# A change to a kernel

A Trainium2 kernel in Tile. Each change is traced through the code before it is run; then its result is given, and at the end why.

## The inputs

From the reference program:

~~~python
D_MODEL = 1024
BATCH = 1
SEQ = 1024
DEPTH = 2
GRID_W = 64
CTX_LEN = 256
HEAD_DIM = 64
N_Q_HEADS = 16
N_KV_HEADS = 4
Q_PER_KV = N_Q_HEADS // N_KV_HEADS
D_ATTN = N_Q_HEADS * HEAD_DIM
D_KV = N_KV_HEADS * HEAD_DIM
D_LRU = D_MODEL
LRU_BLOCKS = 16
LRU_BLOCK = D_LRU // LRU_BLOCKS
CONV_W = 4
CONV_PAD_LEFT = 2
LRU_C = 8.0
ROPE_THETA = 10000.0
Q_BLOCK = 128
EPS = 1e-6
D_IN = 2 * D_ATTN + 2 * D_KV + 2 * D_LRU + 2 * D_MODEL
kernel_name = "hybrid_gqa_rglru_dit_trunk"
_drawn_inputs = setup_inputs
def setup_inputs(seed: int = 0) -> dict:
    key = jax.random.key(seed)
    ks = jax.random.split(key, 20)
    def nrm(k, shape, s):
        return jax.random.normal(k, shape, jnp.float32) * s
    a0 = jax.random.uniform(ks[14], (DEPTH, 2, D_LRU), jnp.float32, minval=0.9, maxval=0.999)
    return {
        "x": nrm(ks[0], (BATCH, SEQ, D_MODEL), 1.0),
        "c": nrm(ks[1], (BATCH, D_MODEL), 1.0),
        "ctx": nrm(ks[2], (BATCH, CTX_LEN, D_MODEL), 1.0),
        "c_ctx": nrm(ks[3], (D_MODEL,), 1.0),
        "norm_g": 1.0 + nrm(ks[4], (DEPTH, D_MODEL), 0.05),
        "w_mod": nrm(ks[5], (DEPTH, D_MODEL, 3 * D_MODEL), 0.5 * D_MODEL ** -0.5),
        "b_mod": nrm(ks[6], (DEPTH, 3 * D_MODEL), 0.01),
        "w_in": nrm(ks[7], (DEPTH, D_MODEL, D_IN), D_MODEL ** -0.5),
        "q_norm_g": 1.0 + nrm(ks[8], (DEPTH, HEAD_DIM), 0.05),
        "k_norm_g": 1.0 + nrm(ks[9], (DEPTH, HEAD_DIM), 0.05),
        "conv_w": nrm(ks[10], (DEPTH, CONV_W, D_LRU), CONV_W ** -0.5),
        "conv_b": nrm(ks[11], (DEPTH, D_LRU), 0.01),
        "lru_gate_w": nrm(ks[12], (DEPTH, 2, 2, LRU_BLOCKS, LRU_BLOCK, LRU_BLOCK), LRU_BLOCK ** -0.5),
        "lru_gate_b": nrm(ks[13], (DEPTH, 2, 2, D_LRU), 0.01),
        "lru_lambda": jnp.log(a0) - jnp.log1p(-a0),
        "w_a_out": nrm(ks[15], (DEPTH, D_ATTN, D_MODEL), D_ATTN ** -0.5),
        "w_b_out": nrm(ks[16], (DEPTH, D_LRU, D_MODEL), D_LRU ** -0.5),
        "w_out": nrm(ks[17], (DEPTH, D_MODEL, D_MODEL), D_MODEL ** -0.5),
    }
def setup_inputs(seed=0):
    import zlib
    import numpy as np
    out = dict(_drawn_inputs(seed))
    spreads = {}
    factors = {'ctx': 6.576,
     'c_ctx': 3.161,
     'norm_g': 3.872,
     'b_mod': 5.01,
     'q_norm_g': 8.0,
     'k_norm_g': 8.0,
     'conv_b': 8.0,
     'lru_gate_b': 8.0}
    for name, (base, spread) in spreads.items():
        noise = np.random.default_rng([zlib.crc32(name.encode()), seed]).standard_normal(out[name].shape)
        drawn = base * np.exp(spread * noise) if base else spread * noise
        out[name] = __import__('jax').numpy.asarray(drawn.astype(out[name].dtype))
    for name, factor in factors.items():
        out[name] = (out[name] * factor).astype(out[name].dtype)
    return out
~~~

## The kernel

This version passes the check below. Parts that the changes do not touch are left out, as marked.

~~~python
import heapq
from contextlib import ExitStack
import numpy as np
import concourse.bass as bass
import concourse.tile as tile
from concourse import mybir
from concourse._compat import with_exitstack
import concourse._compat as _compat
def _warn_once_fixed(msg, *args, **kwargs):
    pass
_compat.warn_once_per_call_stack = _warn_once_fixed
_compat.log.warn_once_per_call_stack = _warn_once_fixed
try:
    import concourse.bass as _b
    _b.log.warn_once_per_call_stack = _warn_once_fixed
except Exception:
    pass
F32 = mybir.dt.float32
F32R = mybir.dt.float32r
AF = mybir.ActivationFunctionType
OP = mybir.AluOpType
AX = mybir.AxisListType
PSUM = bass.MemoryType.PSUM
DRAM = bass.MemoryType.DRAM
D = 1024
SEQ = 1024
CTX = 256
TOK = SEQ + CTX
DEPTH = 2
KT = 8
EPS = 1e-6
Q0, K0, V0, GA0, U0, GB0, GMA0, GMB0 = 0, 8, 10, 12, 20, 28, 36, 44
CH = {"L0": (256, 512), "L1": (768, 512), "C": (0, 256)}
PC = {}
_n = 0
for _name, _w in (("norm_g", 8), ("b_mod", 24), ("qg", 1), ("kg", 1), ("conv_w", 32),
                  ("conv_b", 8), ("gate_b", 32), ("lam", 16)):
    PC[_name] = (_n, _n + _w)
    _n += _w
PW = _n
def r32(ap):
    return ap.bitcast(F32)
class Timeline:
    def __init__(self):
        self.now, self.n, self.heap = 0.0, 0, []
    def at(self, delay, fn):
        self.n += 1
        heapq.heappush(self.heap, (self.now + delay, self.n, fn))
    def pump(self):
        while self.heap and self.heap[0][0] <= self.now:
            heapq.heappop(self.heap)[2]()
    def fill(self, gen):
        for _ in gen:
            self.pump()
    def drain(self):
        while self.heap:
            self.now = max(self.now, self.heap[0][0])
            heapq.heappop(self.heap)[2]()
@with_exitstack
def trunk_kernel(ctx: ExitStack, tc: tile.TileContext, xT, cc, par, wmod, win, wgate, wo,
                 rope_c, rope_s, selt_in, out):
    nc = tc.nc
    V, S, G, DMA = nc.vector, nc.scalar, nc.gpsimd, nc.sync
    ctx.enter_context(tc.manual_schedule(engines={mybir.EngineType.PE}))
    tl = Timeline()
    const = ctx.enter_context(tc.tile_pool(name="const", bufs=1))
    wpool = ctx.enter_context(tc.tile_pool(name="wts", bufs=2))
    hpool = ctx.enter_context(tc.tile_pool(name="hid", bufs=1))
    ring = ctx.enter_context(tc.tile_pool(name="ring", bufs=1))
    psum = ctx.enter_context(tc.tile_pool(name="psum", bufs=1, space=PSUM))
    dram = ctx.enter_context(tc.tile_pool(name="scratch", bufs=1, space=DRAM))
    def ptile(tag, name):
        bufs = {"g": 2, "s1": 2, "s2": 2, "av": 1, "x": 1}[tag]
        return psum.tile([128, 512], F32, name=name, tag=tag, bufs=bufs)
    banks = {"order": ["g"], "i": 0}
    def use_banks(*tags):
        banks["order"], banks["i"] = tags, 0
    def gbank(name):
        banks["i"] += 1
        return ptile(banks["order"][banks["i"] % len(banks["order"])], name)
    def mix(name):
        return ring.tile([128, 1286], F32, name=name, tag="mix", bufs=4)
    def sm(name, dt=F32):
        return ring.tile([128, 512], dt, name=name, tag="sm", bufs=3)
    def mm(o, a, b, start, stop):
        n = 1
        for d in b.shape[1:]:
            n *= d
        if b.dtype == F32R:
            tl.now += 0.216 * n / 512
        else:
            tl.now += max(0.21, 0.858 * n / 512)
        nc.tensor.matmul(o, a, b, start=start, stop=stop)
    def tr(o, a):
        tl.now += 0.109
        nc.tensor.transpose(o, a, ident)
    par_sb = const.tile([128, DEPTH, PW], F32, name="par")
    DMA.dma_start(par_sb, par)
    cc_sb = const.tile([128, KT, 2], F32, name="cc")
    DMA.dma_start(cc_sb, cc)
    sel = const.tile([128, 2], F32, name="sel")
# ... lines 102 to 104 left out
    ones = const.tile([128, 1], F32, name="ones")
    V.memset(ones, 1.0)
    hs_f = sm("hsf")
    V.memset(hs_f[:, 0:256], 0.0)
    V.memset(hs_f[:, 0:64], 1.0)
    V.memset(hs_f[:, 192:256], 1.0)
    half_sel = const.tile([128, 2, 128], F32R, name="halfsel")
    V.tensor_copy(half_sel, hs_f[:, 0:256].rearrange("p (a b) -> p a b", a=2))
    ident = const.tile([128, 128], F32, name="ident")
# ... lines 114 to 116 left out
    def p(l, name, i=0, n=1):
        a = PC[name][0] + i
        return par_sb[:, l, a:a + n]
    cs = const.tile([128, KT, 2], F32, name="cs")
    ct = const.tile([128, KT, 2], F32, name="ct")
    S.activation(ct, cc_sb, AF.Tanh, scale=0.5)
    V.scalar_tensor_tensor(cs, ct, 1.0, cc_sb, op0=OP.add, op1=OP.mult)
    V.tensor_scalar(cs, cs, 0.5, None, op0=OP.mult)
    sp4, hgb, gq8 = {}, {}, {}
    for l in range(DEPTH):
        lam = p(l, "lam", 0, 16)
        t = const.tile([128, 6, 16], F32, name="spt", tag="spt")
        V.tensor_scalar(t[:, 1], lam, -1.0, None, op0=OP.mult)
        V.tensor_max(t[:, 0], lam, t[:, 1])
        S.activation(t[:, 1], t[:, 0], AF.Exp, scale=-1.0)
        V.tensor_scalar(t[:, 2], t[:, 1], 2.0, None, op0=OP.add)
        V.reciprocal(t[:, 3], t[:, 2])
        V.tensor_mul(t[:, 2], t[:, 1], t[:, 3])
        V.tensor_mul(t[:, 3], t[:, 2], t[:, 2])
        V.tensor_scalar(t[:, 4], t[:, 3], 1.0 / 17.0, 1.0 / 15.0, op0=OP.mult, op1=OP.add)
        for n in (13, 11, 9, 7, 5, 3, 1):
            V.tensor_mul(t[:, 4], t[:, 4], t[:, 3])
            V.tensor_scalar(t[:, 4], t[:, 4], 1.0 / n, None, op0=OP.add)
        V.scalar_tensor_tensor(t[:, 4], t[:, 4], 2.0, t[:, 2], op0=OP.mult, op1=OP.mult)
        V.tensor_scalar(t[:, 5], lam, -1.0, 0.0, op0=OP.mult, op1=OP.max)
        V.tensor_add(t[:, 4], t[:, 4], t[:, 5])
        sp = const.tile([128, 2, 16], F32, name=f"sp{l}")
# ... lines 144 to 146 left out
        hb = const.tile([128, 32], F32, name=f"hgb{l}")
        V.tensor_scalar(hb, p(l, "gate_b", 0, 32), 0.5, None, op0=OP.mult)
        hgb[l] = hb
        gq8[l] = const.tile([128, 1], F32, name=f"gq8{l}")
        V.tensor_scalar(gq8[l], p(l, "qg"), 0.125, None, op0=OP.mult)
    def split(dst_hi, dst_lo, src, hi_eng="v", lo_eng="v"):
        if hi_eng == "v":
            V.tensor_copy(dst_hi, src)
        elif hi_eng == "g":
            G.tensor_scalar(dst_hi, src, 1.0, 0.0, op0=OP.mult, op1=OP.add)
        else:
            S.activation(dst_hi, src, AF.Copy)
        (V if lo_eng == "v" else G).tensor_sub(dst_lo, src, r32(dst_hi))
    def gm_order(l):
        rest = [o + t for t in range(8) for o in (GMB0, GMA0)]
        order, last = rest[:1], rest.pop()
        rest = rest[1:]
        for i in range(22):
            t = max(0, int((i - 1) / 2.44 + 0.49))
            if round(2.44 * t + 1) == i and t < 8:
                order.append(GA0 + t)
            else:
                order.append(rest.pop(0))
        assert not rest and len(order) == 23
        return order + [last]
    seq = []
    for l in range(DEPTH):
# ... lines 174 to 181 left out
    def w_load(i):
        if i < len(seq) and i not in raws:
            raws[i] = wpool.tile([128, KT, 128], F32, name="wraw", tag="wraw", bufs=1)
            DMA.dma_start(raws[i].rearrange("p k n -> p (k n)"), seq[i])
    def w_split(i):
        if i < len(seq) and i not in ready:
            w_load(i)
            hi = wpool.tile([128, KT, 128], F32R, name="whi", tag="whi")
            lo = wpool.tile([128, KT, 128], F32R, name="wlo", tag="wlo")
            split(hi, lo, raws[i], "g", "v")
            ready[i] = hi, lo
    def w_next():
        i = pos[0]
        pos[0] += 1
        w_split(i)
        return i, ready[i]
    def w_ahead(i):
        w_split(i + 1)
        tl.at(3.5, lambda: w_load(i + 2))
    def gemm(ps, w, h, n):
        hi, lo = w
        xh, xl = h
        for k in range(KT):
            mm(ps[:, :n], hi[:, k], xh[:, k, :n], k == 0, False)
            mm(ps[:, :n], hi[:, k], xl[:, k, :n], False, False)
            mm(ps[:, :n], lo[:, k], xh[:, k, :n], False, k == KT - 1)
            yield
    def gemm_tile(h, chs, evac):
        i, w = w_next()
        w_ahead(i)
        for c in chs:
            ps = gbank("gps")
            yield from gemm(ps, w, h[c], CH[c][1])
            evac(c, ps)
    mods = {}
    def modulation(l, blocks, wtile):
        if l not in mods:
            mods[l] = [const.tile([128, 24, 2], F32, name=f"m{l}"), None, None]
        m = mods[l][0]
        for b in blocks:
            ps = ptile("av", "modps")
            for k in range(KT):
                wm = wtile()
                DMA.dma_start(wm, wmod[l, k * 128:(k + 1) * 128, b * 512:(b + 1) * 512])
                mm(ps[0:2], cs[:, k], wm, k == 0, k == KT - 1)
                yield
            row = sm("mrow")
            S.activation(row[0:2], ps[0:2], AF.Copy)
            for _ in range(4):
                yield
            pt = ptile("x", "modpt")
            for j in range(4):
                tl.now += 0.109
                nc.tensor.transpose(pt[:, 2 * j:2 * j + 2], row[0:2, j * 128:(j + 1) * 128], ident[0:2, 0:2])
            V.tensor_add(m[:, 4 * b:4 * b + 4], pt[:, 0:8].rearrange("p (j s) -> p j s", s=2),
                         p(l, "b_mod", 4 * b, 4)[:, :, None].to_broadcast([128, 4, 2]))
            if b == 3:
                a = mods[l][1] = const.tile([128, 8, 2], F32, name=f"ma{l}")
                V.scalar_tensor_tensor(a, m[:, 8:16], 1.0,
                                       p(l, "norm_g", 0, 8)[:, :, None].to_broadcast([128, 8, 2]),
                                       op0=OP.add, op1=OP.mult)
            if b == 5:
                gt = mods[l][2] = const.tile([128, 8, 2], F32, name=f"mg{l}")
                V.tensor_scalar(gt, m[:, 16:24], 0.5, None, op0=OP.mult)
    HS = {"L0": ("h0", "h1"), "L1": ("h2", "h3"), "C": ("c0", "c1")}
    H = {}
    def htile(tag, n):
        return hpool.tile([128, KT, n], F32R, name=tag, tag=tag, bufs=1)
    sqa = {}
    def sq_add(work, c, j, x):
        n = CH[c][1]
        if j == 0:
            sqa[c] = hpool.tile([128, 512], F32, name="sqa", tag=HS[c][0], bufs=1)
            S.activation(sqa[c][:, :n], x, AF.Square)
        else:
            sq = sm("sq")
            S.activation(sq[:, :n], x, AF.Square)
            V.tensor_add(sqa[c][:, :n], sqa[c][:, :n], sq[:, :n])
    def rsqrt_small(ss, scale, t):
        V.tensor_scalar(t[:, 1], ss, scale, EPS, op0=OP.mult, op1=OP.add)
        S.activation(t[:, 2], t[:, 1], AF.Sqrt)
        V.reciprocal(t[:, 3], t[:, 2])
        V.tensor_mul(t[:, 2], t[:, 3], t[:, 3])
        V.scalar_tensor_tensor(t[:, 2], t[:, 2], -0.5, t[:, 1], op0=OP.mult, op1=OP.mult)
        V.scalar_tensor_tensor(t[:, 0], t[:, 2], 1.5, t[:, 3], op0=OP.add, op1=OP.mult)
    def norm_chunk(l, c, xs, gap):
# ... lines 268 to 271 left out
        def sums():
            box["ss"] = ptile("av", "ssn")
            for j in range(nt):
                mm(box["ss"][:, j:j + 1], sqa[c][:, j * 128:(j + 1) * 128], ones, True, True)
            t = const.tile([128, 4, 4], F32, name="rst", tag="rst", bufs=2)
            rsqrt_small(box["ss"][:, :nt], 1.0 / D, t[:, :, :nt])
            box["r"] = t
            tl.at(2.5, bcast)
        def bcast():
            box["rb"] = ptile("av", "rb")
            for j in range(nt):
                mm(box["rb"][:, j * 128:(j + 1) * 128],
                   box["r"][:, 0, j:j + 1].to_broadcast([128, 128]), ident, True, True)
            H[c] = htile(HS[c][0], n), htile(HS[c][1], n)
            for k in range(KT):
                tl.at(0.5 + k * gap, lambda k=k: make(k))
        def make(k):
            a, m = mods[l][1], mods[l][0]
            hi, lo = H[c]
            xn = sm("xn")
            V.scalar_tensor_tensor(xn[:, :n], xs[:, k, :n], a[:, k, st:st + 1], box["rb"][:, :n],
                                   op0=OP.mult, op1=OP.mult)
            S.activation(hi[:, k], xn[:, :n], AF.Identity, bias=m[:, k, st:st + 1])
            V.scalar_tensor_tensor(lo[:, k], xn[:, :n], m[:, k, st:st + 1], r32(hi[:, k]),
                                   op0=OP.add, op1=OP.subtract)
        return sums
    def dtile(l, name, shape):
        return dram.tile(shape, F32, name=f"{name}_{l}")
    def och_of(l):
        return ("L0", "L1") if l == DEPTH - 1 else ("L0", "C", "L1")
    ALL = ("L0", "C", "L1")
    class Group:
        def __init__(self, l, tiles, g, chs, store):
            self.l, self.tiles, self.g, self.chs, self.store = l, tiles, g, chs, store
            self.qg, self.ss, self.left = {}, None, 2 * len(chs)
        def evac(self, i, c, ps):
            off, n = CH[c]
            if i not in self.qg:
                self.qg[i] = mix("qg")
            S.activation(self.qg[i][:, off:off + n], ps[:, :n], AF.Copy, scale=self.g)
            sq = sm("sqq")
            S.activation(sq[:, :n], ps[:, :n], AF.Square)
            tl.at(1.6, lambda: self.sums(i, c, sq))
        def sums(self, i, c, sq):
            off, n = CH[c]
            if self.ss is None:
                self.ss = ptile("x", "ssq")
            for j in range(n // 128):
                o = ((off // 128 + j) * 2 + i) * 2
                mm(self.ss[:, o:o + 2], sq[:, j * 128:(j + 1) * 128], sel, True, True)
            self.left -= 1
            if self.left == 0:
                tl.at(0.3, self.norm)
        def norm(self):
            work = self.work()
            t = work.tile([128, 4, 40], F32, name="rst", tag="rstq")
            a = 0 if "C" in self.chs else 8
            rsqrt_small(self.ss[:, a:40], 1.0 / 64, t[:, :, a:40])
            self.t = t
            tl.at(7.0, self.rows)
        def rows(self):
            work = self.work()
            self.rr = {}
            for c in self.chs:
                off, n = CH[c]
                pt = ptile("av", "rows")
                for j in range(n // 128):
                    o = (off // 128 + j) * 4
                    tr(pt[0:4, j * 128:(j + 1) * 128], self.t[:, 0, o:o + 4])
                rh = work.tile([4, 512], F32R, name="rh", tag="rh", bufs=3)
                rl = work.tile([4, 512], F32R, name="rl", tag="rl", bufs=3)
                S.activation(rh[:, :n], pt[0:4, :n], AF.Copy)
                V.tensor_sub(rl[:, :n], pt[0:4, :n], r32(rh[:, :n]))
                self.rr[c] = rh, rl
            d = 2.0
            for i in range(2):
                for c in self.chs:
                    tl.at(d, lambda i=i, c=c: self.apply(i, c))
                    d += 1.8 if c == "C" else 3.0
        def apply(self, i, c):
            work = self.work()
            off, n = CH[c]
            rh, rl = self.rr[c]
            bc = ptile("s2", "bc")
            mm(bc[:, :n], work.selt[:, i], rh[:, :n], True, False)
            mm(bc[:, :n], work.selt[:, i], rl[:, :n], False, True)
            a = self.qg[i][:, off:off + n]
            if c != "C":
                o = off - CTX
                rc, rs = work.rope
                sh = work.tile([128, 512], F32, name="sh", tag="sh")
                V.stream_shuffle(sh, a, [(i_ + 16) % 32 for i_ in range(32)])
                t1 = work.tile([128, 512], F32, name="t1", tag="t1")
# ... lines 365 to 368 left out
            f = work.tile([128, 512], F32, name="qf", tag="qf")
            V.tensor_mul(f[:, :n], bc[:, :n], a[:, :n])
            hl = work.tile([128, 2, 512], F32R, name="qhl", tag="qhl")
            split(hl[:, 0, :n], hl[:, 1, :n], f[:, :n])
            self.store(self.tiles[i], c, hl)
        def products(self, i, chs, w):
            for c in chs:
                ps = gbank("qps")
                yield from gemm(ps, w, H[c], CH[c][1])
                self.evac(i, c, ps)
    LD = {}
    def layer_dram(l):
        och = och_of(l)
        d = LD[l] = {}
        d["q"] = {(t, c): dtile(l, f"q{t}{c}", [2, 128, CH[c][1]]) for t in range(8) for c in och}
        d["k"] = {t: dtile(l, f"k{t}", [2, 128, TOK]) for t in range(2)}
        d["v"] = dtile(l, "v", [4, 128, 10, 128])
        d["zb"] = {(t, c): dtile(l, f"zb{t}{c}", [128, CH[c][1]]) for t in range(8) for c in och}
        d["za"] = {(t, c): dtile(l, f"za{t}{c}", [128, CH[c][1]]) for t in range(8) for c in och}
        d["gm"] = {(t, c): dtile(l, f"gm{t}{c}", [128, CH[c][1]]) for t in range(16) for c in och}
    def make_groups(l):
        d = LD[l]
        def store_k(t, c, hl):
            off, n = CH[c]
            DMA.dma_start(d["k"][t][:, :, off:off + n].rearrange("s p n -> p s n"), r32(hl[:, :, :n]))
        def store_q(t, c, hl):
            n = CH[c][1]
            DMA.dma_start(d["q"][t, c].rearrange("s p n -> p s n"), r32(hl[:, :, :n]))
        gs = [Group(l, (2 * i, 2 * i + 1), gq8[l], och_of(l), store_q) for i in range(4)]
        gs.append(Group(l, (0, 1), p(l, "kg"), ALL, store_k))
        return gs
    def first_products(g):
        i0, w0 = w_next()
        w_split(i0 + 1)
        tl.at(3.5, lambda: w_load(i0 + 2))
        yield from g.products(0, [c for c in g.chs if c != "L1"], w0)
        i1, w1 = w_next()
        yield from g.products(1, [c for c in g.chs if c != "L1"], w1)
        yield "half"
        yield from g.products(0, ["L1"], w0)
        w_ahead(i1)
        yield from g.products(1, ["L1"], w1)
    for l in range(DEPTH):
        layer_dram(l)
    groups = make_groups(0)
    first = first_products(groups[0])
    def weave(a, b):
        for x in a:
            next(b, None)
            next(b, None)
            yield x
        yield from b
    def take_half(gen):
        for x in gen:
            if x == "half":
                return
            yield
    use_banks("g", "s1")
    with tc.tile_pool(name="prep", bufs=2, reuse_waits="tile") as work:
        xs = {}
        def load_x(c):
            off, n = CH[c]
            xs[c] = work.tile([128, KT, n], F32, name="xs" + c, bufs=1)
            for k in range(KT):
                DMA.dma_start(xs[c][:, k], xT[:, k, off:off + n])
        load_x("L0")
        mod0 = modulation(0, (0, 1, 2, 3), lambda: work.tile([128, 512], F32, name="wm", tag="wm", bufs=12))
        for j in range(KT):
            sq_add(work, "L0", j, xs["L0"][:, j])
        for i, _ in enumerate(mod0):
            if i == 20:
                load_x("C")
        load_x("L1")
        norm_chunk(0, "L0", xs["L0"], 1.4)()
        tl.drain()
        for j in range(KT):
# ... lines 445 to 447 left out
        for j in range(KT):
            sq_add(work, "L1", j, xs["L1"][:, j])
        tl.at(0.0, norm_chunk(0, "L1", xs["L1"], 1.5))
        tl.fill(take_half(first))
        tl.drain()
    x_src = {c: (lambda j, c=c: xT[:, j, CH[c][0]:CH[c][0] + CH[c][1]]) for c in CH}
    for l in range(DEPTH):
        last = l == DEPTH - 1
        och = och_of(l)
        dd = LD[l]
        with tc.tile_pool(name="qk", bufs=2, reuse_waits="tile") as work:
            class Work:
                tile = staticmethod(work.tile)
            rc = work.tile([128, SEQ], F32, name="rc", bufs=1)
            DMA.dma_start(rc, rope_c)
            rs = work.tile([128, SEQ], F32, name="rs", bufs=1)
            DMA.dma_start(rs, rope_s)
            Work.rope = rc, rs
            selt_f = sm("seltf")
            DMA.dma_start(selt_f[0:4, 0:256], selt_in)
            selt = Work.selt = work.tile([4, 2, 128], F32R, name="selt", bufs=1)
            V.tensor_copy(selt, selt_f[0:4, 0:256].rearrange("p (a b) -> p a b", a=2))
            for g in groups:
                g.work = lambda: Work
            wvh = work.tile([128, KT, 256], F32R, name="wvh", bufs=1)
            wvl = work.tile([128, KT, 256], F32R, name="wvl", bufs=1)
            def load_wv(i, k):
                wvr = sm("wvr")
                DMA.dma_start(wvr, win[l, V0 + i][:, 512 * k:512 * k + 512])
                cs_ = slice(i * 128, (i + 1) * 128)
                def f():
                    split(wvh[:, 4 * k:4 * k + 4, cs_], wvl[:, 4 * k:4 * k + 4, cs_],
                          wvr.rearrange("p (k n) -> p k n", k=4), "g", "v")
                tl.at(3.0, f)
            for i in range(2):
                for k in range(2):
                    tl.at(30.0 + 10.0 * (2 * i + k), lambda i=i, k=k: load_wv(i, k))
            tl.fill(first)
            for g in groups[1:]:
# ... lines 487 to 490 left out
            def values():
                for tt in (2, 3, 4, 5, 0, 1, 6, 7, 8, 9):
                    c = "C" if tt < 2 else ("L0" if tt < 6 else "L1")
                    o = tt * 128 - CH[c][0]
                    xh, xl = H[c]
                    ps = gbank("vps")
                    for k in range(KT):
                        sh, sl = xh[:, k, o:o + 128], xl[:, k, o:o + 128]
                        mm(ps[:, :256], sh, wvh[:, k], k == 0, False)
                        mm(ps[:, :256], sh, wvl[:, k], False, False)
                        mm(ps[:, :256], sl, wvh[:, k], False, k == KT - 1)
                        if k % 2:
                            yield
                    st = work.tile([128, 4, 2, 64], F32R, name="vst", tag="vst")
                    pv = ps[:, :256].rearrange("p (h d) -> p h d", d=64)
                    S.activation(st[:, :, 0], pv, AF.Copy)
                    V.tensor_sub(st[:, :, 1], pv, r32(st[:, :, 0]))
                    DMA.dma_start(dd["v"][:, :, tt].rearrange("h p (s d) -> p h s d", s=2), r32(st))
            tl.fill(values())
            tl.drain()
        use_banks("g", "av", "g", "x")
        with tc.tile_pool(name="lru", bufs=1, reuse_waits="tile") as work:
            sp = sp4[l]
            class Lru:
                def __init__(self, t):
                    self.t, self.left = t, len(ALL)
                    self.gr = work.tile([128, 4, 128], F32, name="gr", bufs=1)
                    DMA.dma_start(self.gr, wgate[l, t])
                    self.gh = work.tile([128, 4, 128], F32R, name="gh", bufs=2)
                    self.gl = work.tile([128, 4, 128], F32R, name="gl", bufs=2)
                    split(self.gh, self.gl, self.gr, "g", "v")
                    self.up = mix("up")
                    G.memset(self.up[:, 0:2], 0.0)
                    G.memset(self.up[:, 258:261], 0.0)
                    G.memset(self.up[:, 1285:1286], 0.0)
                    self.g2 = None
                def wt(self, name, bufs=1, dt=F32):
                    return work.tile([128, TOK], dt, name=name, tag=name, bufs=bufs)
                def evac_u(self, c, ps):
                    off, n = CH[c]
                    o = 2 if c == "C" else off + 5
                    S.activation(self.up[:, o:o + n], ps[:, :n], AF.Copy)
                    self.left -= 1
                    if self.left == 0:
                        self.conv()
                def conv(self):
# ... lines 537 to 542 left out
                    uc = self.uc = self.wt("uc", 2)
                    V.scalar_tensor_tensor(uc[:, 0:256], up[:, 3:259], cw[3], c0[:, 0:256],
                                           op0=OP.mult, op1=OP.add)
                    V.scalar_tensor_tensor(uc[:, 256:], up[:, 262:1286], cw[3], c0[:, 259:1283],
                                           op0=OP.mult, op1=OP.add)
                    self.uh, self.ul = self.wt("uh", dt=F32R), self.wt("ul", dt=F32R)
                    split(self.uh, self.ul, uc)
                    self.tg = [[self.wt(f"tr{d}"), self.wt(f"ti{d}")] for d in range(2)]
                    self.todo = [(d, gi, c) for d in range(2) for gi in range(2) for c in ("C", "L0", "L1")]
                    tl.at(13.5, self.gate)
                def gate(self):
                    d, gi, c = self.todo.pop(0)
                    dg = 2 * d + gi
                    off, n = CH[c]
                    ps = ptile("s1" if len(self.todo) % 2 else "s2", "gtps")
                    gh, gl, uh, ul = self.gh, self.gl, self.uh, self.ul
                    mm(ps[:, :n], gh[:, dg], uh[:, off:off + n], True, False)
                    mm(ps[:, :n], gh[:, dg], ul[:, off:off + n], False, False)
                    mm(ps[:, :n], gl[:, dg], uh[:, off:off + n], False, True)
                    S.activation(self.tg[d][gi][:, off:off + n], ps[:, :n], AF.Tanh, scale=0.5,
                                 bias=hgb[l][:, dg * 8 + self.t:dg * 8 + self.t + 1])
                    if self.todo:
                        tl.at(0.3, self.gate)
                    else:
                        self.coeffs()
                def coeffs(self):
# ... lines 569 to 581 left out
                    for a, a2, ti in co:
                        S.activation(a2, a2, AF.Sqrt, scale=0.25)
                    for d, (a, a2, ti) in enumerate(co):
                        G.tensor_mul(a2, a2, ti)
                        h = ti
# ... lines 587 to 600 left out
                def evac_g(self, c, ps):
                    off, n = CH[c]
                    if self.g2 is None:
                        self.g2 = mix("g2")
                    th = sm("gbt")
                    S.activation(th[:, :n], ps[:, :n], AF.Tanh, scale=0.5)
                    tl.at(0.9, lambda: V.scalar_tensor_tensor(
                        self.g2[:, off:off + n], th[:, :n], 1.0, ps[:, :n], op0=OP.add, op1=OP.mult))
            for t in range(8):
# ... lines 610 to 612 left out
            def evac_gm(t):
                def f(c, ps):
                    n = CH[c][1]
                    th = sm("gmt")
                    S.activation(th[:, :n], ps[:, :n], AF.Tanh, scale=0.5)
                    tl.at(1.2, lambda: DMA.dma_start(dd["gm"][t, c], th[:, :n]))
                return f
            gates = {}
            def evac_ga(t):
                def f(c, ps):
                    off, n = CH[c]
                    if t not in gates:
                        gates[t] = mix("ga2")
                    th = sm("gat")
                    S.activation(th[:, :n], ps[:, :n], AF.Tanh, scale=0.5)
                    tl.at(0.9, lambda: V.scalar_tensor_tensor(
                        gates[t][:, off:off + n], th[:, :n], 1.0, ps[:, :n], op0=OP.add, op1=OP.mult))
                return f
            fills = []
            for o in gm_order(l):
                ev = evac_ga(o - GA0) if o < U0 else evac_gm(o - GMA0)
                fills.append(lambda ev=ev: gemm_tile(H, och, ev))
            tl.fill(fills.pop(0)())
            tl.drain()
        use_banks("g")
        with tc.tile_pool(name="att", bufs=2, reuse_waits="tile") as work:
            kv = {}
            def load_kv(g):
                k1 = work.tile([128, TOK], F32R, name="k1", tag="k1")
                k2 = work.tile([128, TOK], F32R, name="k2", tag="k2")
                t, r0 = g // 2, (g % 2) * 64
                DMA.dma_start(r32(k1[0:64]), dd["k"][t][0, r0:r0 + 64])
                DMA.dma_start(r32(k1[64:128]), dd["k"][t][0, r0:r0 + 64])
                DMA.dma_start(r32(k2[0:64]), dd["k"][t][1, r0:r0 + 64])
                G.memset(r32(k2[64:128]), 0.0)
                G.memset(r32(k2[64:65]), 1.0)
                v = work.tile([128, 10, 128], F32R, name="vv", tag="vv")
                DMA.dma_start(r32(v), dd["v"][g])
                kv[g] = k1, k2, v
            mzs = []
            for i in range(3):
                mz = work.tile([128, 4, 65], F32, name=f"mz{i}", bufs=1)
# ... lines 655 to 657 left out
            cnt = [0]
            def add(g, fn):
                cnt[0] += 1
                ev.append((g, cnt[0], fn))
            zt = {}
            class Unit:
                def __init__(self, i, t, c, e, g0):
                    self.i, self.t, self.c, self.e, self.g0 = i, t, c, e, g0
                    self.nkt = 2 if e == 2 else 10
                    self.P = {}
                    add(g0 - 14.5 if i else -18, self.load)
                    nb = 1 if e == 2 else 3
                    pieces = [(j, b) for j in range(4) for b in range(nb)]
                    for x, (j, b) in enumerate(pieces):
                        add(g0 - 12.4 + 8.8 * x / len(pieces), lambda j=j, b=b: self.s1(j, b))
                    add(g0 - 3.2, self.smax)
                    add(g0 - 2.0, self.aug)
                    for kt in range(self.nkt):
                        add(g0 + kt, lambda kt=kt: self.s2(kt))
                        add(g0 + kt + 2.2, lambda kt=kt: self.av(kt))
                    add(g0 + self.nkt + 1.25, self.evac)
                    add(g0 + self.nkt + 2.0, self.lparts)
                    if e:
                        add(g0 + self.nkt + 4.0, self.lsum)
                        add(g0 + self.nkt + 4.7, self.done)
                def load(self):
                    qa = self.qa = work.tile([128, 512], F32R, name="qa", tag="qa", bufs=3)
                    qb = self.qb = work.tile([128, 512], F32R, name="qb", tag="qb", bufs=3)
                    G.memset(r32(qb[64:128]), 0.0)
                    q = dd["q"][self.t, self.c]
                    for s, dst in ((0, qa[0:64]), (1, qa[64:128]), (0, qb[0:64])):
                        if self.e < 2:
                            DMA.dma_start(r32(dst), q[s, self.e * 64:self.e * 64 + 64])
                        else:
                            DMA.dma_start(r32(dst).rearrange("p (h n) -> p h n", h=2),
                                          q[s].rearrange("(h p) n -> p h n", h=2))
                    self.mp = work.tile([128, 4, 4], F32, name="mp", tag="mp", bufs=3)
                def s1(self, j, b):
                    k1 = kv[self.t // 2][0]
                    n = 256 if self.e == 2 or b == 2 else 512
                    ps = ptile("s1", "s1ps")
                    mm(ps[:, :n], self.qa[:, j * 128:(j + 1) * 128], k1[:, b * 512:b * 512 + n], True, True)
                    tl.at(0.3, lambda: V.reduce_max(self.mp[:, j, b:b + 1], ps[:, :n], axis=AX.X))
                def smax(self):
                    mz = mzs[self.i % 3]
                    nb = 1 if self.e == 2 else 3
                    V.reduce_max(mz[:, :, 64], self.mp[:, :, :nb], axis=AX.X)
                def aug(self):
                    mz = mzs[self.i % 3]
                    pt = ptile("x", "mtps")
                    for j in range(4):
                        tr(pt[0:65, j * 128:(j + 1) * 128], mz[:, j, :])
                    S.activation(self.qb[64:65], pt[64:65, :], AF.Copy, scale=-1.0)
                def s2(self, kt):
                    k1, k2, _ = kv[self.t // 2]
                    ks = slice(kt * 128, (kt + 1) * 128)
                    ps = ptile("s2", "s2ps")
                    mm(ps, k1[:, ks], self.qa, True, False)
                    mm(ps, k2[:, ks], self.qb, False, True)
                    pf = work.tile([128, 512], F32, name="pf", tag="pf", bufs=3)
                    ph = work.tile([128, 512], F32R, name="ph", tag="ph", bufs=3)
                    pl = work.tile([128, 512], F32R, name="pl", tag="pl", bufs=3)
                    S.activation(pf, ps, AF.Exp)
                    S.activation(ph, ps, AF.Exp)
                    tl.at(1.4, lambda: V.tensor_sub(pl, pf, r32(ph)))
                    self.P[kt] = ph, pl
                    tl.at(1.0, lambda: self.add(kt, pf))
                def add(self, kt, pf):
                    if kt == 0:
                        self.first = pf
                        self.acc = work.tile([128, 512], F32, name="acc", tag="acc", bufs=2)
                    elif kt == 1:
                        G.tensor_add(self.acc, self.first, pf)
                    else:
                        G.tensor_add(self.acc, self.acc, pf)
                def av(self, kt):
                    v = kv[self.t // 2][2]
                    if kt == 0:
                        self.o = ptile("av", "avps")
                    ph, pl = self.P.pop(kt)
                    mm(self.o, v[:, kt], ph, kt == 0, False)
                    mm(self.o, v[:, kt], pl, False, kt == self.nkt - 1)
                def evac(self):
                    off, n = CH[self.c]
                    if self.t not in zt:
                        zt[self.t] = mix("z")
                    z, o = zt[self.t][:, off:off + n], self.o
                    for h, cs_ in (((self.e, slice(0, n)),) if self.e < 2 else
                                   ((0, slice(0, n)), (1, slice(n, 2 * n)))):
                        a, b = slice(64 * h, 64 * h + 64), slice(64 - 64 * h, 128 - 64 * h)
                        S.activation(z[a], o[b, cs_], AF.Copy)
                        tl.at(0.9, lambda z=z[a], o=o[a, cs_]: V.tensor_add(z, o, z))
                def lparts(self):
                    self.ah = work.tile([128, 512], F32R, name="ah", tag="ah", bufs=2)
                    self.al = work.tile([128, 512], F32R, name="al", tag="al", bufs=2)
                    G.tensor_scalar(self.ah, self.acc, 1.0, 0.0, op0=OP.mult, op1=OP.add)
                    tl.at(1.5, lambda: V.tensor_sub(self.al, self.acc, r32(self.ah)))
                    state[self.t, self.c, self.e] = self.ah, self.al
                def lsum(self):
                    n = CH[self.c][1]
                    lp = self.lp = ptile("x", "lps")
                    if self.e == 2:
                        ps_ = [(0, self.ah[:, 0:n]), (0, self.al[:, 0:n]), (1, self.ah[:, n:]), (1, self.al[:, n:])]
                    else:
                        ps_ = [(e, x) for e in range(2) for x in state[self.t, self.c, e]]
                    for x, (e, b) in enumerate(ps_):
                        mm(lp[:, :n], half_sel[:, e], b[:, :n], x == 0, x == 3)
                def done(self):
                    off, n = CH[self.c]
                    z = zt[self.t][:, off:off + n]
                    rl = sm("rl")
                    def part(o):
                        V.reciprocal(rl[:, o:o + 128], self.lp[:, o:o + 128])
                        if o + 128 < n:
                            tl.at(1.6, lambda: part(o + 128))
                        else:
                            tl.at(1.0, finish)
                    def finish():
                        V.scalar_tensor_tensor(rl[:, :n], rl[:, :n], 0.5, gates[self.t][:, off:off + n],
                                               op0=OP.mult, op1=OP.mult)
                        V.tensor_mul(z, z, rl[:, :n])
                        tl.at(2.0, lambda: DMA.dma_start(dd["za"][self.t, self.c], z))
                    part(0)
            state = {}
            g0, cost, i = 5.0, 0.0, 0
            for t in range(8):
                if t % 2 == 0:
                    add(g0 - 19 if t else -19, lambda t=t: load_kv(t // 2))
                for c, e in [("L0", 0), ("L0", 1), ("L1", 0), ("L1", 1)] + ([] if last else [("C", 2)]):
                    Unit(i, t, c, e, g0)
                    i += 1
                    ctxu = e == 2
                    g0 += 2 if ctxu else 10
                    cost += (4 * 0.108 + 2 * 0.864 + 0.45 if ctxu else 4 * 0.54 + 10 * 0.864 + 0.45)
                    if e:
                        cost += 0.864 * CH[c][1] / 512
            ev.sort(key=lambda x: (x[0], x[1]))
            first_g = ev[0][0]
            span = ev[-1][0] - first_g
            tail_fill = fills.pop()
            fcost = sum(24 * 0.216 * sum(CH[c][1] for c in och) / 512 for _ in fills)
            pace = (cost + fcost) / span
            start = tl.now
            for g, _, fn in ev:
                heapq.heappush(tl.heap, (start + (g - first_g) * pace, tl.n, fn))
                tl.n += 1
            for f in fills:
                tl.fill(f())
            tl.drain()
        use_banks("g", "s1", "s2")
        with tc.tile_pool(name="outp", bufs=1, reuse_waits="tile") as work:
            def load_z(src, c, hi, lo):
                n = CH[c][1]
                for k in range(KT):
                    raw = sm("zraw")
                    DMA.dma_start(raw[:, :n], src[k, c])
                    split(hi[:, k], lo[:, k], raw[:, :n])
                return hi, lo
            def wtile(tag, n, dt=F32R):
                return work.tile([128, KT, n], dt, name=tag, tag=tag)
            def za_load(c):
                ht = {"L0": ("h0", "h1"), "L1": ("h2", "h3"), "C": ("c0", "c1")}[c]
                n = CH[c][1]
                return load_z(dd["za"], c, htile(ht[0], n), htile(ht[1], n))
            def halves(h, nxt):
                half = [c for c in (("L0", "C"), ("L1",))[h] if c in och]
                A = h == 0
                n = {c: CH[c][1] for c in half}
                zb = {}
                for c in half:
                    if c == "C":
                        zb[c] = load_z(dd["zb"], c, htile("c0", 256), htile("c1", 256))
                    elif c == "L0":
                        zb[c] = load_z(dd["zb"], c, wtile("e0", 512), wtile("e1", 512))
                    else:
                        zb[c] = nxt.pop()
                yield "loaded"
                za = {half[0]: za_load(half[0])}
                m = {c: wtile({"C": "mC", "L0": "mL", "L1": "f"}[c], n[c], F32) for c in half}
                def gate_tile(i, c):
                    tg = mix("tg")
                    DMA.dma_start(tg[:, :n[c]], dd["gm"][i, c])
                    return tg[:, :n[c]]
                for j in range(KT):
                    tg = {c: gate_tile(8 + j, c) for c in half}
                    def evac(c, ps):
                        V.scalar_tensor_tensor(m[c][:, j], tg[c], 1.0, ps[:, :n[c]], op0=OP.add, op1=OP.mult)
# ... lines 845 to 847 left out
                for c in half:
# ... lines 849 to 852 left out
                    else:
                        mc = work.tile([128, 2, KT, 256], F32R, name="mgC", tag="f")
# ... lines 855 to 857 left out
                    def evac(c, ps):
                        V.scalar_tensor_tensor(tg[c], tg[c], 1.0, ps[:, :n[c]], op0=OP.add, op1=OP.mult)
                        V.tensor_add(tg[c], tg[c], m[c][:, j])
                        split(mg[c][0][:, j], mg[c][1][:, j], tg[c], "a", "v")
# ... lines 862 to 871 left out
                    def evac(c, ps):
                        off = CH[c][0]
                        st = 1 if c == "C" else 0
                        V.scalar_tensor_tensor(x1[c][:, j], ps[:, :n[c]], gt[:, j, st:st + 1], xr[c],
                                               op0=OP.mult, op1=OP.add)
                        if last:
                            DMA.dma_start(out[:, j, off - CTX:off - CTX + n[c]], x1[c][:, j])
                        else:
                            sq_add(work, c, j, x1[c][:, j])
# ... lines 881 to 919 left out
    c2, s2 = np.concatenate([c, c]), np.concatenate([s, s])
# ... lines 921 to 930 left out
    def cols(a):
        a = a.reshape(DEPTH, -1, 128)
        return a.transpose(2, 0, 1)
# ... lines 934 to 937 left out
    def wtiles(w):
        lead, n = w.shape[:-2], w.shape[-1]
        w = w.reshape(lead + (KT, 128, n // 128, 128))
        k = len(lead)
        w = w.transpose(tuple(range(k)) + (k + 2, k + 1, k, k + 3))
        return w.reshape(w.shape[:-2] + (KT * 128,))
# ... lines 944 to 950 left out
    c2, s2, selt = _tables()
    return [xT, cc, par, wm, win, wg, wo, c2, s2, selt]
_NAMES = ["xT", "cc", "par", "wmod", "win", "wgate", "wo", "ropec", "ropes", "selt"]
def kernel(**inputs):
# ... lines 955 to 958 left out
    for name, a in zip(_NAMES, _layout(inputs)):
        a = np.ascontiguousarray(a)
        arrays[f"in_{name}_dram"] = a
        args.append(nc.dram_tensor(f"in_{name}_dram", a.shape, mybir.dt.from_np(a.dtype),
                                   kind="ExternalInput").ap())
    args.append(nc.dram_tensor("out_0_dram", (128, KT, SEQ), F32, kind="ExternalOutput").ap())
# ... lines 965 to 970 left out
~~~

## The check

Each version is built for the chip and then run in the instruction-level simulator with its race detector on. The run must end, and the outputs must be finite and agree with the reference within bounds. A version can fail by a data race, a semaphore race, a deadlock, NaN or inf, wrong values, a read of memory that it has not written, or a refusal by the build. The simulator fills memory that was never written with NaN and refuses most reads of bytes that still belong to an earlier tile. Tile gives a tile its slot at its first write; tiles of one tag take their slots in the order in which the code first writes them, while other ready work may be reordered; a deadlock over slots is found when the kernel is built. The race detector takes semaphore waits and drains, with what follows from them, as order. Queue order serves between TensorE's matmuls and transposes, except in the row-tile case below; on another engine it does not order a compute instruction's write after an earlier compute instruction's read, whatever the distance. It also counts as data races, when nothing orders them, two engines on one PSUM bank and 32-partition quadrant, reads included; two matmuls from different row tiles of one tiling mode into one bank and quadrant; and two Pool instructions in which different Q7 cores both read or both write the same 16 partitions, the cores being counted from each operand's start partition. A wait on an engine's compute instruction covers its earlier compute instructions. Most reads of SBUF or PSUM bytes last written under another tensor's name are refused, padding included.

## Change 1, to the kernel above

~~~diff
--- before.py
+++ after.py
@@ -70,7 +70,7 @@
     psum = ctx.enter_context(tc.tile_pool(name="psum", bufs=1, space=PSUM))
     dram = ctx.enter_context(tc.tile_pool(name="scratch", bufs=1, space=DRAM))
     def ptile(tag, name):
-        bufs = {"g": 2, "s1": 2, "s2": 2, "av": 1, "x": 1}[tag]
+        bufs = {"g": 2, "s1": 2, "s2": 2, "av": 2}[tag]
         return psum.tile([128, 512], F32, name=name, tag=tag, bufs=bufs)
     banks = {"order": ["g"], "i": 0}
     def use_banks(*tags):
@@ -229,7 +229,7 @@
             S.activation(row[0:2], ps[0:2], AF.Copy)
             for _ in range(4):
                 yield
-            pt = ptile("x", "modpt")
+            pt = ptile("s2", "modpt")
             for j in range(4):
                 tl.now += 0.109
                 nc.tensor.transpose(pt[:, 2 * j:2 * j + 2], row[0:2, j * 128:(j + 1) * 128], ident[0:2, 0:2])
@@ -315,7 +315,7 @@
         def sums(self, i, c, sq):
             off, n = CH[c]
             if self.ss is None:
-                self.ss = ptile("x", "ssq")
+                self.ss = ptile("av", "ssq")
             for j in range(n // 128):
                 o = ((off // 128 + j) * 2 + i) * 2
                 mm(self.ss[:, o:o + 2], sq[:, j * 128:(j + 1) * 128], sel, True, True)
@@ -334,7 +334,7 @@
             self.rr = {}
             for c in self.chs:
                 off, n = CH[c]
-                pt = ptile("av", "rows")
+                pt = ptile("s2", "rows")
                 for j in range(n // 128):
                     o = (off // 128 + j) * 4
                     tr(pt[0:4, j * 128:(j + 1) * 128], self.t[:, 0, o:o + 4])
@@ -413,9 +413,9 @@
     groups = make_groups(0)
     first = first_products(groups[0])
     def weave(a, b):
-        for x in a:
-            next(b, None)
-            next(b, None)
+        for i, x in enumerate(a):
+            if i > 24:
+                next(b, None)
             yield x
         yield from b
     def take_half(gen):
@@ -508,7 +508,7 @@
                     DMA.dma_start(dd["v"][:, :, tt].rearrange("h p (s d) -> p h s d", s=2), r32(st))
             tl.fill(values())
             tl.drain()
-        use_banks("g", "av", "g", "x")
+        use_banks("g", "av")
         with tc.tile_pool(name="lru", bufs=1, reuse_waits="tile") as work:
             sp = sp4[l]
             class Lru:
@@ -549,7 +549,7 @@
                     split(self.uh, self.ul, uc)
                     self.tg = [[self.wt(f"tr{d}"), self.wt(f"ti{d}")] for d in range(2)]
                     self.todo = [(d, gi, c) for d in range(2) for gi in range(2) for c in ("C", "L0", "L1")]
-                    tl.at(13.5, self.gate)
+                    tl.at(17.0, self.gate)
                 def gate(self):
                     d, gi, c = self.todo.pop(0)
                     dg = 2 * d + gi
@@ -665,21 +665,22 @@
                     self.i, self.t, self.c, self.e, self.g0 = i, t, c, e, g0
                     self.nkt = 2 if e == 2 else 10
                     self.P = {}
-                    add(g0 - 14.5 if i else -18, self.load)
+                    late = not last and t and c == "L0" or e == 2
+                    add(-18 if i == 0 else g0 - 11.8 if late else g0 - 14.5, self.load)
                     nb = 1 if e == 2 else 3
                     pieces = [(j, b) for j in range(4) for b in range(nb)]
                     for x, (j, b) in enumerate(pieces):
-                        add(g0 - 12.4 + 8.8 * x / len(pieces), lambda j=j, b=b: self.s1(j, b))
+                        add(g0 - (9.6 - 6.2 * x / len(pieces) if late else 12.4 - 8.8 * x / len(pieces)), lambda j=j, b=b: self.s1(j, b))
                     add(g0 - 3.2, self.smax)
                     add(g0 - 2.0, self.aug)
                     for kt in range(self.nkt):
                         add(g0 + kt, lambda kt=kt: self.s2(kt))
                         add(g0 + kt + 2.2, lambda kt=kt: self.av(kt))
                     add(g0 + self.nkt + 1.25, self.evac)
-                    add(g0 + self.nkt + 2.0, self.lparts)
+                    add(g0 + self.nkt + (4.0 if e == 2 else 2.0), self.lparts)
                     if e:
-                        add(g0 + self.nkt + 4.0, self.lsum)
-                        add(g0 + self.nkt + 4.7, self.done)
+                        add(g0 + self.nkt + (7.0 if e == 2 else 4.0), self.lsum)
+                        add(g0 + self.nkt + (7.7 if e == 2 else 4.7), self.done)
                 def load(self):
                     qa = self.qa = work.tile([128, 512], F32R, name="qa", tag="qa", bufs=3)
                     qb = self.qb = work.tile([128, 512], F32R, name="qb", tag="qb", bufs=3)
@@ -704,7 +705,7 @@
                     V.reduce_max(mz[:, :, 64], self.mp[:, :, :nb], axis=AX.X)
                 def aug(self):
                     mz = mzs[self.i % 3]
-                    pt = ptile("x", "mtps")
+                    pt = ptile("s1", "mtps")
                     for j in range(4):
                         tr(pt[0:65, j * 128:(j + 1) * 128], mz[:, j, :])
                     S.activation(self.qb[64:65], pt[64:65, :], AF.Copy, scale=-1.0)
@@ -755,19 +756,21 @@
                     state[self.t, self.c, self.e] = self.ah, self.al
                 def lsum(self):
                     n = CH[self.c][1]
-                    lp = self.lp = ptile("x", "lps")
+                    lp = self.lp = ptile("s1", "lps")
                     if self.e == 2:
                         ps_ = [(0, self.ah[:, 0:n]), (0, self.al[:, 0:n]), (1, self.ah[:, n:]), (1, self.al[:, n:])]
                     else:
                         ps_ = [(e, x) for e in range(2) for x in state[self.t, self.c, e]]
                     for x, (e, b) in enumerate(ps_):
                         mm(lp[:, :n], half_sel[:, e], b[:, :n], x == 0, x == 3)
+                    self.rl = sm("rl")
+                    S.activation(self.rl[:, :n], lp[:, :n], AF.Copy)
                 def done(self):
                     off, n = CH[self.c]
                     z = zt[self.t][:, off:off + n]
-                    rl = sm("rl")
+                    rl = self.rl
                     def part(o):
-                        V.reciprocal(rl[:, o:o + 128], self.lp[:, o:o + 128])
+                        V.reciprocal(rl[:, o:o + 128], rl[:, o:o + 128])
                         if o + 128 < n:
                             tl.at(1.6, lambda: part(o + 128))
                         else:
~~~

### Trace

1. Hunks in order.
- `ptile`: tag "x" goes, "av" gets 2 slots; banks 2+2+2+2 = 8.
- `modulation`: `modpt` moves to "s2".
- `Group.sums`: `ssq` moves to "av".
- `Group.rows`: `rows` moves from "av" to "s2".
- `weave`: `b` advances once per step, only after step 24.
- LRU phase: `use_banks("g", "av")`.
- `Lru.conv`: `gate` delay 13.5 becomes 17.0.
- `Unit.__init__`: `late` units load and run `s1` later; for `e == 2`, `lparts`, `lsum`, `done` come later. Tags qa, qb, mp, acc, ah, al, mix.
- `aug`: `mtps` moves to "s1".
- `lsum`/`done`: `lps` moves to "s1"; ScalarE copies it into `rl` (tag "sm"); reciprocal in place.

2. PSUM space and leftover "x". Each tile is 512 fp32, one bank; 8 tiles fill the 8 banks, as before. All four printed `ptile("x", ...)` calls and the `use_banks` entry are changed. The left-out lines of `halves` and `norm_chunk` are not printed.

3. `modpt` in "s2". Can TensorE block on its own later work? `pt` is written by four transposes and read at once by `V.tensor_add(m[...], pt...)`. In the output phase `gbank` also draws "s2"; each `ps` there is read by `evac(c, ps)` right after its gemm. If `modulation` is woven in, a gemm holds at most one "s2" slot across a yield, and `modpt` takes the second. No cycle.

4. `ssq` in "av". In prep `ssq` stays live: `left = 6` for group 0, and the last two sums come only in the qk phase. Meanwhile `norm_chunk` uses `ssn` and `rb` in the other slot. `rb` after `ssn` waits for `rsqrt_small`, already emitted. The `ssn` of L1 against the `rb` of C depends on left-out lines 445 to 447; with "av" at 1 slot these tiles already alternated in one bank, and one slot stays free for them beside `ssq`. In the qk phase two `ssq` can be live, one more than "x" allowed.

5. `rows` in "s2" with `bc`. `rows` allocates three `pt` in a row; the third waits for `S.activation(rh...)` and `V.tensor_sub(rl...)` of the first, both emitted earlier. These need rh/rl slots (bufs 3), released by the previous group's `apply` matmuls, whose timing is unchanged. `bc` is read by `V.tensor_mul(f, bc, a)` in the same call. Two slots suffice.

6. LRU banks. Order g, av alternates; before, g, av, g, x gave four banks, and 2+2 gives four again. Delayed readers such as `tl.at(0.9, ...scalar_tensor_tensor(... ps ...))` fire within one chunk (24 matmuls, 2.6 to 5.2 time units), while a slot returns after four chunks. The later `gate` only shifts emission; its callers at lines 610 to 612 and `weave`'s caller are left out. `yield from b` still finishes `b`.

7. Attention event times, layer 0. For tile t with base B: units at B, B+10, B+20, B+30 (L0/0, L0/1, L1/0, L1/1), C at B+40, next L0/0 at B+42, L0/1 at B+52. `late` holds for C always and for L0 units when t > 0.
- L1/1: load B+15.5, last `s2` B+39, `evac` B+41.25, `lparts` B+42, `lsum` B+44, `done` B+44.7.
- C: load B+28.2, `s1` B+30.4 to 35.05, `smax` 36.8, `aug` 38, `s2` 40, 41, `av` 42.2, 43.2, `evac` 43.25, `lparts` 46, `lsum` 49, `done` 49.7.
- next L0/0: load B+30.2, `s1` from 32.4 to 38.08 (9.6 − 6.2·11/12 = 3.92 before g0), `smax` 38.8, `s2` 42 to 51, `lparts` 54.
- next L0/1: load B+40.2.

8. Is each `mp` entry written before `smax` reads it? The last `s1` is 0.72 g before `smax`. Pace: cost per t is 4·11.25 + 2.61 + 2·0.864 + 0.432 ≈ 49.8, 398 in all; 22 fills × 12.96 = 285; span about 364; pace ≈ 1.88. So 0.72 g is 1.35 units, more than the 0.3 delay of `reduce_max`; in `drain`, heap order keeps 0.3 after the matmul's 0.11 ahead, and in `fill` a burst of due events could reorder only if the clock lagged over a unit. Unit 0 is not late. The margin holds.

9. qa/qb (bufs 3). Write order: L1/0 (B+5.5), L1/1 (15.5), C (28.2), L0/0' (30.2), L0/1' (40.2). C needs the slot of L0/1, last read B+19. L0/0' needs L1/0, last read B+29 < 30.2. L0/1' needs L1/1, last read B+39 < 40.2. L1/0' at B+47.5 needs C, read until 41. All releases precede. `mzs[i % 3]`: each `smax` to `aug` pair is 1.2 g long and pairs on one buffer are far apart.

10. acc (bufs 2), first written in `add` at `kt == 1`. L1/1 writes near B+31.5, released by `lparts` B+42 plus 1.5 units, B+42.8. C writes near B+41.5, needing L1/0's slot, free since B+33. L0/0' writes near B+43.5 (`s2(1)` at 43, its matmuls 0.43, then 1.0), needing L1/1's slot: the `V.tensor_sub(self.al, ...)` was emitted at 42.8. C's acc is released at 46.8, L0/1' writes at 53.5. Fits.

11. ah/al (bufs 2). Writes: L1/0 at B+32, L1/1 at 42, C at 46, L0/0' at 54, L0/1' at 64. C needs L1/0's slot, released by `lsum` at 44 < 46. L0/0' needs L1/1's, also 44. L0/1' needs C's, released at 49. L1/0' at 74 follows `lsum` at 66. Every release is emitted first.

12. "s1" with `s1ps`, `mtps`, `lps`. Readers: `reduce_max` 0.3 later, the copy in `aug` at once, the new `S.activation(self.rl[:, :n], lp[:, :n], AF.Copy)` at once. A cycle needs two further "s1" tiles before a delayed `reduce_max`, and even then VectorE's reduce needs no later TensorE work; VectorE is not under `manual_schedule`. The copy needs an "sm" slot, taken up next.

13. "sm" (bufs 3). `rl` now lives from `lsum` to `finish`: 0.7 g plus 3·1.6 + 1.0 = 5.8 units, about 3.8 g; for C 0.7 g plus 2.6 units. L1/1's `rl` ends near B+47.8, C's begins at 49: one `rl` at a time. Fills add `gat` (freed 0.9 later by VectorE) and `gmt` (DMA 1.2 later), one per chunk, at least 2.6 units apart. At most three are live, and the short ones release on readers that need no later TensorE work. `finish` needs `gates[t]`, written by fills placed near index 2.44·t + 1, and `done` is no earlier than before.

14. "mix" (bufs 4). `z` of t lives to C's store, about B+49.7 plus 4.6 units, B+52.2; `z` of t+1 is first written at B+53.25. `gates[t]` is released near B+51.1 instead of B+48.1. Live at worst: z(t), gates[t], gates[t+1], one free slot; gates[t+2] comes about 44 g after gates[t+1]. Four slots cover it.

15. In-place reciprocal. `rl[:, :n]` is fully written by the copy under its own name; parts cover o = 0, 128, … up to n − 128, input and output identical, SBUF fp32. `lp` now has one reader engine, and Tile adds the waits. Values equal the old ones.

16. Weighing. No printed line yields a certain fault. The remaining risk is a slot deadlock: `ssq` holding one "av" slot in the output phase beside `modps`, `ssn`, `rb`, where the rewoven order lies in left-out lines; one slot remains for them as before. The riskiest new printed access is C's `ah` write at B+46, closed by `add(g0 + self.nkt + (7.0 if e == 2 else 4.0), self.lsum)` of L1/1 at B+44. The version should pass.

Verdict before the run: it passes the check (chance of passing: 62 in 100).

### Result

The version read memory that it had not written, or went out of bounds.

~~~text
RuntimeError: Attempt to read data for sbuf tensor mp_6134 (id: 720) accessed memory that's potentially conflicting with
  - mp_5569 (line 695, id: 621)
~~~

## Trying a fix

The message says that a read of mp_6134 met bytes still held by mp_5569, the tile allocated at line 695. `smax` alone reads `mp`. Its deferred writer is `reduce_max`, queued 0.3 after `s1` has run. The change puts the last `s1` of a late L0 unit at g0-3.92 and `smax` at g0-3.2: 0.72 g, or 1.35 units. Step 8 doubted a lag over one unit, but C's `aug` (0.436) and L1/1's `s2` (0.432) fall at B+38, 0.15 before that `s1`. After a fill step of 0.648 the lag reaches 1.37, the matmul adds 0.216, and the reduction is queued at 1.88, behind `smax`. The late `s1` line sets this off. A repair must emit every reduction before `smax`; issuing it inside `s1` does so at any lag.

~~~diff
--- before.py
+++ after.py
@@ -699,5 +699,5 @@
                     ps = ptile("s1", "s1ps")
                     mm(ps[:, :n], self.qa[:, j * 128:(j + 1) * 128], k1[:, b * 512:b * 512 + n], True, True)
-                    tl.at(0.3, lambda: V.reduce_max(self.mp[:, j, b:b + 1], ps[:, :n], axis=AX.X))
+                    V.reduce_max(self.mp[:, j, b:b + 1], ps[:, :n], axis=AX.X)
                 def smax(self):
                     mz = mzs[self.i % 3]
~~~

Every `s1` event precedes its `smax` in the heap, so all reductions are now emitted first, for late and other units alike. The "s1" bank gets its reader before any later tile of that tag, and no tile or slot is added. VectorE's order may shift, but Tile supplies its waits. The remaining risk is a slot deadlock or a fault in the output phase, where `modps`, `ssn`, `rb` and `ssq` share "av" and some lines are left out. Chance of passing: 72 in 100.

The patched version passed the check.

The check passed, so the reordered reductions were the whole fault; the patched version was not run on a chip. The patch cures it and gives up only the 0.3 emission delay. "or 1.35 units" is 1.33, since the pace is 1.86; "1.37" is 1.36. "the matmul adds 0.216" is 0.108, as that last piece is 256 wide; "1.88" becomes 1.77, still past `smax`. The deferred `pl`, `acc` and `al` writes keep the running clock.

## Why change 1 failed

`Timeline.at` counts from `self.now`, the running clock, and not from the event's due time, while `smax` stands at a fixed place in the heap. The reduction falls behind once the last `s1` fires about 0.92 units late: 1.33 less 0.3 and 0.108. Before the change ten-step units had 1.13 g, about 2.1 units, and C had 2.6 g. On a chip (not run) a stale maximum cancels in the quotient unless the exponential overflows or underflows.

The trace in hindsight. Step 8 asked the right question and closed it with "The margin holds", without estimating the lag, though step 7's table places the crowded events and the printed costs of `mm` and `tr` give their length. It also did not compare the gap with the old one. Its span of 364 is the old one: with C's `done` at +7.7 it is about 368. Its clause on `drain` leaves out the lag too, since matmuls fired there advance `tl.now` as well and can make the next events late. Steps 10, 13 and 14 placed `tl.at` callbacks at nominal times under the same assumption; no run shows a fault there. Step 16 ranked an "av" deadlock highest; the patched version keeps those tags and has none. The access it called riskiest, C's `ah` write, is not the one the message reports, and its forecast of a pass was false.

To carry over. When event times in an emission scheduler are tightened and a write is deferred by a delay counted from the running clock, add up the worst clock lag at that point and check that the deferred write is still emitted before its fixed-time reader.
